# A change to a kernel

A Trainium2 kernel in raw Bass. Each change is traced through the code before it is run; then its result is given, and at the end why.

## The inputs

From the reference program:

~~~python
D_MODEL = 2048
BATCH = 1
SEQ = 256
DEPTH = 2
EXPAND = 2
W_MIX = EXPAND * D_MODEL
W_CONV = W_MIX // 2
CONV_GROUPS = 16
CONV_WIDTH = 3
N_RET_HEADS = 8
W_RET = W_MIX - W_CONV
RET_DV = W_RET // N_RET_HEADS
RET_DK = RET_DV // 2
W_QK = N_RET_HEADS * RET_DK
RET_CHUNK = 128
ROPE_THETA = 10000.0
NORM_EPS = 1e-6
W_IN_SPLITS = (W_CONV, W_CONV, W_CONV, W_CONV, W_QK, W_QK, W_RET, W_RET)
W_IN_TOTAL = sum(W_IN_SPLITS)
kernel_name = "hybrid_shortconv_retention_parallel_heads"
_drawn_inputs = setup_inputs
def setup_inputs(seed: int = 0) -> dict:
    key = jax.random.key(seed)
    ks = jax.random.split(key, 12)
    f32 = jnp.float32
    x = jax.random.normal(ks[0], (BATCH, SEQ, D_MODEL), f32)
    c = jax.random.normal(ks[1], (BATCH, D_MODEL), f32)
    offset = jax.random.randint(ks[2], (BATCH, 1), 0, 1024, dtype=jnp.int32)
    positions = jnp.arange(SEQ, dtype=jnp.int32)[None, :] + offset
    norm_pre = 1.0 + 0.05 * jax.random.normal(ks[3], (DEPTH, D_MODEL), f32)
    norm_post = 1.0 + 0.05 * jax.random.normal(ks[4], (DEPTH, D_MODEL), f32)
    w_ada = 0.1 * D_MODEL ** -0.5 * jax.random.normal(ks[5], (DEPTH, D_MODEL, 3 * D_MODEL), f32)
    b_ada = 0.01 * jax.random.normal(ks[6], (DEPTH, 3 * D_MODEL), f32)
    w_in = D_MODEL ** -0.5 * jax.random.normal(ks[7], (DEPTH, D_MODEL, W_IN_TOTAL), f32)
    conv_w = CONV_WIDTH ** -0.5 * jax.random.normal(ks[8], (DEPTH, CONV_WIDTH, W_CONV), f32)
    gn_gain = 1.0 + 0.05 * jax.random.normal(ks[9], (DEPTH, W_RET), f32)
    w_out = W_MIX ** -0.5 * jax.random.normal(ks[10], (DEPTH, W_MIX, D_MODEL), f32)
    return {"x": x, "c": c, "positions": positions, "norm_pre": norm_pre, "norm_post": norm_post,
            "w_ada": w_ada, "b_ada": b_ada, "w_in": w_in, "conv_w": conv_w,
            "gn_gain": gn_gain, "w_out": w_out}
def setup_inputs(seed=0):
    import zlib
    import numpy as np
    out = dict(_drawn_inputs(seed))
    spreads = {}
    factors = {'norm_pre': 6.423, 'norm_post': 8.0, 'b_ada': 3.971, 'gn_gain': 200.0}
    for name, (base, spread) in spreads.items():
        noise = np.random.default_rng([zlib.crc32(name.encode()), seed]).standard_normal(out[name].shape)
        drawn = base * np.exp(spread * noise) if base else spread * noise
        out[name] = __import__('jax').numpy.asarray(drawn.astype(out[name].dtype))
    for name, factor in factors.items():
        out[name] = (out[name] * factor).astype(out[name].dtype)
    return out
~~~

## The kernel

This version passes the check below. Parts that the changes do not touch are left out, as marked.

~~~python
import math
from contextlib import ExitStack
import numpy as np
import concourse.bass as bass
from concourse import mybir
F32 = mybir.dt.float32
F32R = mybir.dt.float32r
I32 = mybir.dt.int32
ALU = mybir.AluOpType
ACT = mybir.ActivationFunctionType
P = 128
D = 2048
S = 256
LAYERS = 2
KT = D // P
NT = S // P
W_CONV = 2048
HEADS = 8
DK, DV = 128, 256
W_QK = HEADS * DK
CONV_K = 3
EPS = 1e-6
COL_GB, COL_GC, COL_U, COL_G = 0, W_CONV, 2 * W_CONV, 3 * W_CONV
COL_Q = 4 * W_CONV
COL_V = COL_Q + 2 * W_QK
COL_GR = COL_V + HEADS * DV
BLK = 512
TILES = BLK // P
CK = 4
GROUPS = KT // CK
SLOTS = 4
QK, VV, GC, UU, GB, GG, GR = range(7)
BLOCKS = 7
TURNS = 4
CH_TURN = BLOCKS * GROUPS
CH_OUT = (2 * D // (CK * P)) * (D // BLK)
OUT_CH = 2 * D // (CK * P)
CH_LAYER = TURNS * CH_TURN + CH_OUT
POOL_G = 3
LEAD = 4
COL = 32
ADA_START = 8
ADA_TURN = (3, 1)
Z_TURN = 26
Z_OUT = D // P
Z_LAYER = TURNS * Z_TURN + Z_OUT
LO_TURN = 24
LO_LAYER = TURNS * LO_TURN + Z_OUT
PRM_B, PRM_PRE, PRM_POST, PRM_GN, PRM_C, PRM_CW = 0, 96, 128, 160, 192, 208
PRM = 304
def ada_before(layer):
    n = ADA_TURN[layer] * GROUPS
    at = [0] * (CH_TURN + LEAD)
    for i in range(n):
        at[LEAD + 1 + (i * (CH_TURN - LEAD)) // n] += 1
    return at
def mod_points(layer):
    return (GC, GB, GR) if layer == 0 else (GR,)
def build(nc, x, c, positions, norm_pre, norm_post, w_ada, b_ada, w_in, conv_w, gn_gain, w_out,
          consts, decay, out):
    ctx = ExitStack()
    with ctx:
        def sb(name, shape, dt=F32):
            return ctx.enter_context(nc.sbuf_tensor(name, shape, dt))
        def sem(name):
            return ctx.enter_context(nc.semaphore(name))
        xT = sb("xT", [P, KT, S])
        H = sb("H", [P, KT, 2 * S], F32R)
        Y2 = sb("Y2", [P, KT, 2 * S], F32R)
        yr = sb("yr", [P, KT, S])
        stage = sb("stage", [P, SLOTS, CK, BLK])
        w_hi = sb("w_hi", [P, 4, 2, BLK], F32R)
        w_lo = sb("w_lo", [P, 4, 2, BLK], F32R)
        bufA = sb("bufA", [P, 4, S])
        bufB = sb("bufB", [P, 4, S])
        bufC = sb("bufC", [P, 4, S])
        cu = sb("cu", [P, 4, S + 2])
# ... lines 78 to 87 left out
        ident = sb("ident", [P, P + 2])
        ones = sb("ones", [P, P])
# ... lines 90 to 94 left out
        ga = sb("ga", [P, KT])
        gp = sb("gp", [P, KT])
        stats = sb("stats", [P, 4, 6])
        mv = sb("mv", [P, 4, 2])
        rs4 = sb("rs4", [P, 4])
        nb4 = sb("nb4", [P, 4])
        warm = sb("warm", [P, 1])
        mhalf = sb("mhalf", [P, 4])
        var_t, rt, tmp_t = (cu[:, t, 2:S + 2] for t in range(3))
        Z = [ctx.enter_context(nc.psum_tensor(f"Z{t}", [P, 2 * S], F32)) for t in range(4)]
        SC = [ctx.enter_context(nc.psum_tensor(f"SC{t}", [P, 2 * S], F32)) for t in range(2)]
        IN = [ctx.enter_context(nc.psum_tensor(f"IN{t}", [P, 2 * S], F32)) for t in range(2)]
        s_par = sem("params_loaded")
        s_x = sem("x_loaded")
        s_pos = sem("positions_loaded")
# ... lines 110 to 142 left out
        s_o = sem("o_squared")
        s_gp = sem("gate_gain_done")
        s_ou = sem("o_gated")
        s_osum = sem("o_summed")
        s_xn = sem("x_new")
        s_xp = sem("x_new_last_group")
        s_rt = sem("o_rstd_done")
        s_xsq = sem("x_squared")
        s_xsum = sem("x_summed")
        s_var = sem("variance_done")
        s_adapart = sem("ada_chunk_multiplied")
        s_sqrt = sem("sqrt_done")
        s_hf = sem("h_done")
        s_h = sem("h_split")
        s_tp = sem("start_transposes")
        s_tpc = sem("start_copied")
        s_cs = sem("c_silu_done")
        s_tab = sem("angle_done")
# ... lines 161 to 164 left out
        s_oc = [sem("out_copied_v"), sem("out_copied_s")]
        s_out = sem("out_stored")
        s_vd = sem("vector_step")
# ... lines 168 to 171 left out
        def hold(eng, name):
            eng.sem_inc(s_held[name], 1)
        class Steps:
            def __init__(self, eng, s):
                self.eng, self.s, self.n, self.turn, self.per = eng, s, 0, None, 0
            def then(self, ins):
                ins.then_inc(self.s, 1)
                self.n += 1
                self.last = self.n if self.turn is None else self.n + self.turn * self.per
            def wait(self):
                self.eng.wait_ge(self.s, self.last)
            def loop(self, turn, per):
                self.turn, self.per, self.at = turn, per, self.n
            def end(self, turns):
                assert self.n - self.at == self.per, (self.n - self.at, self.per)
                self.n += self.per * (turns - 1)
                self.turn = None
        def stage_pos(layer, j, w):
            base = ADA_START * GROUPS
            for earlier in range(layer):
                base += TURNS * (CH_TURN + ADA_TURN[earlier] * GROUPS) + CH_OUT
            return base + w + sum(ada_before(layer)[:w + 1]) + j * (CH_TURN + ADA_TURN[layer] * GROUPS)
        def out_pos(layer, nb, w):
            return stage_pos(layer, TURNS, 0) + OUT_CH * nb + w
        def ck(layer, j, w):
            return CH_LAYER * layer + w + j * CH_TURN
        def ck_out(layer, nb, w):
            return CH_LAYER * layer + TURNS * CH_TURN + w + nb * OUT_CH
        def z_at(layer, j, b):
            return 4 + Z_LAYER * layer + 4 * b - (2 if b > VV else 0) + j * Z_TURN
        def zlo_at(layer, j, b):
            return LO_LAYER * layer + 4 * b - (4 if b > VV else 0) + j * LO_TURN
        def z_out(layer, nb):
            return 4 + Z_LAYER * layer + TURNS * Z_TURN + nb * 4
        def zlo_out(layer, nb):
            return LO_LAYER * layer + TURNS * LO_TURN + nb * 4
        def ada_no(layer, j, m):
            return ADA_START + (TURNS * ADA_TURN[0] if layer else 0) + m + j * ADA_TURN[layer]
        def ada_bank(b):
            return SC[1] if b == GC else IN[1]
        ADA_WHAT = (((0, 2), (1, 1), (1, 0)), ((1, 2),))
        @block.sync
        def _(sp):
            def load(slot, pos, dst, src, first=False):
                if not first:
                    sp.wait_ge(s_used, pos - SLOTS + 1)
                    hold(sp, "sp")
                sp.dma_start(dst, src).then_inc(s_stage[slot], 16)
            def rows(w, kc):
                return w[kc * CK * P:(kc + 1) * CK * P, :].rearrange("(a p) n -> p a n", p=P)
            sp.dma_start(ident[:, :], consts).then_inc(s_par, 16)
            pr = yr[:, :, :].rearrange("p t s -> p (t s)")
            for l in range(LAYERS):
# ... lines 225 to 230 left out
                sp.dma_start(bufA[48 * l:48 * l + 48, 2, 0:P],
                             conv_w[l, :, :].rearrange("k (r q) -> (k r) q", q=P)).then_inc(s_par, 16)
            sp.dma_start(bufA[96:112, 1, 0:P], c[0, :].rearrange("(r q) -> r q", q=P)).then_inc(s_par, 16)
            pos = 0
            for g in range(GROUPS):
# ... lines 236 to 287 left out
            for g in range(GROUPS):
                for i in range(NT):
                    sp.wait_ge(s_oc[i], g + 1)
                    sp.dma_start(out[0, i * P:(i + 1) * P, g * BLK:(g + 1) * BLK],
                                 stage[:, i, g, :]).then_inc(s_out, 16)
            sp.wait_ge(s_out, 16 * GROUPS * NT)
        @block.scalar
        def _(act):
            def split(slot, value, w, n, block=GROUPS):
                parity = w % 2
                act.wait_ge(s_stage[slot], value)
                for h in range(2):
                    act.wait_ge(s_pe, 4 * n + (4 if h or w % block == 1 else 2))
                    nc.scalar.copy(w_hi[:, 2 * parity + h, :, :],
                                   stage[:, slot, 2 * h:2 * h + 2, :]).then_inc(s_hi, 1)
            def z_low(pe, t, zlo, z):
                act.wait_ge(s_pe, pe)
                act.wait_ge(s_z, z)
                nc.scalar.copy(lo_sb[:, t % 2, :], Z[t][:, S:2 * S]).then_inc(s_zlo, 1)
            def ada_hi(k):
                act.wait_ge(s_acc, k + 1)
                act.wait_ge(s_mm, k)
                nc.scalar.copy(acc_hi[:, :], acc[:, :]).then_inc(s_ahi, 1)
            def sqrt(k):
                act.wait_ge(s_var, k)
                nc.scalar.activation(rt, var_t, ACT.Sqrt).then_inc(s_sqrt, 1)
            def x_squares(base, k):
                for g in range(GROUPS):
                    if k and g == POOL_G:
                        act.wait_ge(s_xp, k)
                    else:
                        act.wait_ge(s_xn, base + g + 1)
                    if g >= 2:
                        act.wait_ge(s_xsum, KT * k + 4 * (g - 1))
                    nc.scalar.activation((bufA, bufB)[g % 2][:, :, :], xT[:, 4 * g:4 * g + 4, :],
                                         ACT.Square).then_inc(s_xsq, 1)
            def h_hi(g, n):
                act.wait_ge(s_hf, n)
                nc.scalar.copy(H[:, 4 * g:4 * g + 4, 0:S], (bufA, bufB)[g % 2][:, :, :]).then_inc(s_yhi, 1)
            act.dma_start(bufC[:, 0, :].bitcast(I32),
                          positions.rearrange("a s -> (a s)").partition_broadcast(P)).then_inc(s_pos, 16)
# ... lines 329 to 331 left out
            for g in range(GROUPS):
                for i in range(2):
                    act.wait_ge(s_tp, 3 + 2 * g + i + 1)
                    nc.scalar.copy(xT[:, 4 * g + 2 * i:4 * g + 2 * i + 2, :],
                                   (SC, IN)[g % 2][i][:, :].rearrange("p (t s) -> p t s", t=2)).then_inc(s_xc, 1)
            act.wait_ge(s_xc, 2 * GROUPS)
            act.sem_inc(s_xn, GROUPS)
            def first_split(l, w):
                p = stage_pos(l, 0, w)
                act.wait_ge(s_k[w], 16 * ((TURNS + 1) * l + 1))
                split(p % SLOTS, 16 * (p // SLOTS + 1), w, ck(l, 0, w))
            x_squares(0, 0)
            ada_hi(0)
            ada_hi(1)
            sqrt(1)
            h_hi(0, 1)
            act.wait_ge(s_tab, 1)
            nc.scalar.activation(sin_t[:, :], bufC[:, 1, :], ACT.Sin).then_inc(s_sin, 1)
            nc.scalar.activation(cos_t[:, :], bufC[:, 1, :], ACT.Sin, scale=0.5).then_inc(s_sin, 1)
            for g in range(1, GROUPS):
                ada_hi(2 * g)
# ... lines 353 to 356 left out
            for l in range(LAYERS):
# ... lines 358 to 404 left out
                def out_block(nb, first=False, last=False):
                    for w in range(LEAD if first else 1, OUT_CH + (0 if last else 1)):
                        pos = out_pos(l, 0, w)
                        split(w % SLOTS, nb * (16 * OUT_CH // SLOTS) + 16 * (pos // SLOTS + 1), w,
                              ck_out(l, nb, w), OUT_CH)
                        if first and w < LEAD + GROUPS:
                            if w == LEAD:
                                act.wait_ge(s_pe, 8 + 4 * ck_out(l, 0, 0))
                                act.wait_ge(s_yr, 4 + 4 * TURNS * (l + 1))
                            q = 4 * (w - LEAD)
                            nc.scalar.copy(H[:, q:q + 4, 0:S], yr[:, q:q + 4, :]).then_inc(s_yhi, 1)
                    if not last:
                        out_z(nb, first)
                def out_z(nb, first=False):
                    for t in range(TILES):
                        z_low(8 + 4 * ck_out(l, nb, OUT_CH - 1) + t + 1, t, 0, z_out(l, nb) + max(0, t - 1))
                    if not first or l:
                        act.wait_ge(s_osum, KT * l + 4 * nb)
                    for t in range(TILES):
                        act.wait_ge(s_z, z_out(l, nb) + t + 1)
                        nc.scalar.activation(bufA[:, t, :], yr[:, bass.ds(nb * 4 + t, 1), :].rearrange("p o s -> p (o s)"),
                                             ACT.Square).then_inc(s_o, 1)
                    act.wait_ge(s_gp, l + 1)
                    act.wait_ge(s_o, KT * l + nb * 4 + 4)
                    for t in range(TILES):
                        o = yr[:, bass.ds(nb * 4 + t, 1), :].rearrange("p o s -> p (o s)")
                        nc.scalar.activation(o, o, ACT.Copy, scale=gp[:, bass.ds(nb * 4 + t, 1)]).then_inc(s_ou, 1)
                out_block(0, first=True)
                with act.Fori(1, 3) as nb:
                    out_block(nb)
                out_block(3, last=True)
                nc.scalar.activation(warm[:, :], ones[:, 0:1], ACT.Sqrt)
                if l < LAYERS - 1:
                    first_split(l + 1, 0)
                    out_z(3)
                    first_split(l + 1, 1)
                else:
                    out_z(3)
                sqrt(2 * l + 2)
                if l < LAYERS - 1:
                    x_squares(GROUPS + POOL_G * l, l + 1)
                    sqrt(2 * l + 3)
            for g in range(GROUPS):
                act.wait_ge(s_ot, 2 * g + 2)
                nc.scalar.copy(stage[:, 1, g, :], (SC, IN)[g % 2][1][:, :]).then_inc(s_oc[1], 1)
        @block.vector
        def _(dve):
            me = Steps(dve, s_vd)
            V = nc.vector
            def split(slot, parity, n, rest=None):
                for h in range(2):
                    dve.wait_ge(s_hi, 2 * n + h + 1)
                    ins = V.tensor_tensor(w_lo[:, 2 * parity + h, :, :], stage[:, slot, 2 * h:2 * h + 2, :],
                                          w_hi[:, 2 * parity + h, :, :].bitcast(F32), ALU.subtract)
                    ins.then_inc(s_lo, 1)
                if rest:
                    rest()
                dve.wait_ge(s_lo, 2 * n + 2)
                used(2 if rest else 1)
            def ada_chunk(slot, value, kc, first, part):
                if part[0] == 0:
                    dve.wait_ge(s_stage[slot], value)
                for a in part:
# ... lines 468 to 471 left out
                    else:
                        me.wait()
                        ins = V.scalar_tensor_tensor(acc[:, :], w, c_silu[:, k:k + 1], acc[:, :],
                                                     ALU.mult, ALU.add)
                    me.then(ins)
                me.wait()
            def ada_low(k):
                dve.wait_ge(s_ahi, k + 1)
                V.tensor_tensor(acc_lo[:, :], acc[:, :], acc_hi[:, :].bitcast(F32), ALU.subtract).then_inc(s_alo, 1)
            def used(count=1):
                dve.sem_inc(s_used, count)
            def mods(k, col, bank):
                dve.wait_ge(s_mm, k + 1)
                V.tensor_tensor(mod[:, bass.ds(col, 4)], ada_bank(bank)[:, 0:8:2], prm[:, bass.ds(col, 4)], ALU.add)\
                    .then_inc(s_mod, 1)
            def z_out_of(t, zlo, dst):
                dve.wait_ge(s_zlo, zlo)
                V.tensor_tensor(dst, Z[t][:, 0:S], lo_sb[:, t % 2, :], ALU.add).then_inc(s_z, 1)
            def variance(sources, start=True):
                for i, src in enumerate(sources):
                    if i == 0 and start:
                        ins = V.tensor_scalar(var_t, src, 1.0 / D, EPS, ALU.mult, ALU.add)
                    else:
                        me.wait()
                        ins = V.scalar_tensor_tensor(var_t, src, 1.0 / D, var_t, ALU.mult, ALU.add)
                    me.then(ins)
                me.wait()
            def rstd(k):
                dve.sem_inc(s_var, 1)
                dve.wait_ge(s_sqrt, k)
                me.then(V.reciprocal(rt, rt))
                me.wait()
                me.then(V.scalar_tensor_tensor(tmp_t, rt, -0.5, rt, ALU.mult, ALU.mult))
                me.wait()
                me.then(V.tensor_tensor(tmp_t, tmp_t, var_t, ALU.mult))
                me.wait()
                me.then(V.scalar_tensor_tensor(rt, tmp_t, 1.5, rt, ALU.add, ALU.mult))
                me.wait()
            def rt4():
                return rt.rearrange("p (o s) -> p o s", o=1).broadcast_to([P, 4, S])
            def h_group(l, g, n):
                buf = (bufA, bufB)[g % 2]
                me.then(V.scalar_tensor_tensor(ga[:, 4 * g:4 * g + 4], mod[:, 48 * l + KT + 4 * g:48 * l + KT + 4 * g + 4],
                                               1.0, prm[:, PRM_PRE + KT * l + 4 * g:PRM_PRE + KT * l + 4 * g + 4],
                                               ALU.add, ALU.mult))
                me.then(V.tensor_tensor(buf[:, :, :], xT[:, 4 * g:4 * g + 4, :], rt4(), ALU.mult))
                me.wait()
                for t in range(4):
                    k = 4 * g + t
                    ins = V.tensor_scalar(buf[:, t, :], buf[:, t, :], ga[:, k:k + 1],
                                          mod[:, 48 * l + k:48 * l + k + 1], ALU.mult, ALU.add)
                    me.then(ins)
                me.wait()
                dve.sem_inc(s_hf, 1)
                dve.wait_ge(s_yhi, n)
                V.tensor_tensor(H[:, 4 * g:4 * g + 4, S:2 * S], buf[:, :, :],
                                H[:, 4 * g:4 * g + 4, 0:S].bitcast(F32), ALU.subtract).then_inc(s_h, 1)
            V.memset(ones[:, :], 1.0).then_inc(s_tpc, 1)
            me.then(V.memset(cu[:, :, 0:2], 0.0))
            me.then(V.memset(ones_r[:, :].bitcast(F32), 1.0))
            dve.sem_inc(s_used, ADA_START * GROUPS)
            me.then(V.memset(c_cols[:, :, :], 0.0))
            me.wait()
            dve.sem_inc(s_tpc, 1)
            dve.sem_inc(s_z, 4)
# ... lines 537 to 545 left out
            for k in range(ADA_START):
                g, part = k // 2, 1 - k % 2
                dve.wait_ge(s_adapart, GROUPS * (k + 1))
                V.tensor_copy(acc[:, :], Z[2 + k % 2][:, :]).then_inc(s_acc, 1)
                ada_low(k)
                mods(k, KT * part + 4 * g, 1)
                if k == 1:
                    dve.wait_ge(s_xsum, KT)
                    variance([SC[0][:, 0:S]])
                    rstd(1)
                if k == ADA_START - 1:
                    split(stage_pos(0, 0, 0) % SLOTS, 0, ck(0, 0, 0))
                if part == 0:
                    dve.wait_ge(s_mod, k + 1)
                    h_group(0, g, g + 1)
            for l in range(LAYERS):
# ... lines 562 to 566 left out
                with dve.Fori(0, TURNS) as j:
                    me.loop(j, PER_TURN[l])
                    seen = 0
                    for w in range(LEAD, CH_TURN + LEAD):
# ... lines 571 to 620 left out
                        for k in (k for k in range(CONV_K) if CONV_STEPS[k] == (b, late)):
# ... lines 622 to 633 left out
                            if k < CONV_K - 1:
                                me.wait()
                            else:
                                ins.then_inc(s_cv, 1)
                        if (b, late) == (GG, 2):
                            dve.wait_ge(s_sg, TURNS * l + 1 + j)
                            dve.wait_ge(s_cg, TURNS * l + 1 + j)
                            V.tensor_tensor(bufC[:, :, :], bufC[:, :, :], bufA[:, :, :], ALU.mult).then_inc(s_y, 1)
                        if b in mod_points(l) and late == 1:
                            m = mod_points(l).index(b)
# ... lines 644 to 646 left out
                def out_block(nb, first=False, last=False):
                    for w in range(LEAD if first else 1, OUT_CH + (0 if last and l == LAYERS - 1 else 1)):
                        split(w % SLOTS, w % 2, ck_out(l, nb, w))
                        if first and w < LEAD + GROUPS:
                            q = 4 * (w - LEAD)
                            dve.wait_ge(s_yhi, yhi0 + TURNS + w - LEAD + 1)
                            V.tensor_tensor(H[:, q:q + 4, S:2 * S], yr[:, q:q + 4, :],
                                            H[:, q:q + 4, 0:S].bitcast(F32), ALU.subtract).then_inc(s_hr, 1)
                        if last and w == OUT_CH - 2:
                            dve.wait_ge(s_osum, KT * l + 12)
                            variance([IN[0][:, 0:S], IN[0][:, S:2 * S], IN[1][:, 0:S]])
                    for t in range(TILES):
                        z_out_of(t, zlo_out(l, nb) + t + 1,
                                 yr[:, bass.ds(nb * 4 + t, 1), :].rearrange("p o s -> p (o s)"))
                dve.wait_ge(s_mod, ada_no(l, TURNS, 0))
                V.tensor_tensor(gp[:, :], mod[:, 48 * l + 2 * KT:48 * l + 3 * KT],
                                prm[:, PRM_POST + KT * l:PRM_POST + KT * l + KT], ALU.mult).then_inc(s_gp, 1)
                dve.wait_ge(s_yr, 4 + 4 * TURNS * (l + 1))
                out_block(0, first=True)
                with dve.Fori(1, 3) as nb:
                    out_block(nb)
                out_block(3, last=True)
                dve.wait_ge(s_osum, KT * (l + 1))
                variance([IN[1][:, S:2 * S]], start=False)
                rstd(2 * l + 2)
                dve.sem_inc(s_rt, 1)
                for g in range(POOL_G):
                    dve.wait_ge(s_ou, KT * l + 4 * g + 4)
                    me.then(V.tensor_tensor(yr[:, 4 * g:4 * g + 4, :], yr[:, 4 * g:4 * g + 4, :], rt4(), ALU.mult))
                    me.wait()
                    V.tensor_tensor(xT[:, 4 * g:4 * g + 4, :], yr[:, 4 * g:4 * g + 4, :], xT[:, 4 * g:4 * g + 4, :],
                                    ALU.add).then_inc(s_xn, 1)
                if l < LAYERS - 1:
                    split(stage_pos(l + 1, 0, 1) % SLOTS, 1, ck(l + 1, 0, 1))
                    dve.wait_ge(s_xsum, KT * (l + 2))
                    variance([SC[0][:, 0:S]])
                    rstd(2 * l + 3)
                    for g in range(GROUPS):
                        h_group(l + 1, g, yhi0 + TURNS + GROUPS + g + 1)
            for g in range(GROUPS):
                dve.wait_ge(s_ot, 2 * g + 1)
                V.tensor_copy(stage[:, 0, g, :], (SC, IN)[g % 2][0][:, :]).then_inc(s_oc[0], 1)
        @block.gpsimd
        def _(pool):
            me = Steps(pool, s_pd)
            G = nc.gpsimd
            def step(ins):
                me.then(ins)
                me.wait()
            step(G.memset(mhalf[:, :], -0.5))
            ang, u, n = bufC[:, 1, :], bufC[:, 2, :], bufC[:, 3, :]
            pool.wait_ge(s_pos, 16)
            pool.wait_ge(s_par, 16 * 12)
            step(G.tensor_copy(u, bufC[:, 0, :].bitcast(I32)))
            step(G.tensor_scalar(ang, u, ident[:, P:P + 1], None, ALU.mult))
            turn = 2 * math.pi
# ... lines 703 to 711 left out
                    step(G.tensor_scalar(u, n, part * scale, None, ALU.mult))
                    step(G.tensor_tensor(ang, ang, u, ALU.subtract))
            edge = float(np.nextafter(np.float32(math.pi), np.float32(0)))
            step(G.tensor_scalar(ang, ang, edge, None, ALU.min))
            step(G.tensor_scalar(ang, ang, -edge, None, ALU.max))
            pool.sem_inc(s_tab, 1)
            pool.wait_ge(s_sin, 2)
            step(G.tensor_tensor(cos_t[:, :], cos_t[:, :], cos_t[:, :], ALU.mult))
            step(G.tensor_scalar(cos_t[:, :], cos_t[:, :], -2.0, 1.0, ALU.mult, ALU.add))
            step(G.tensor_scalar(sin_t[:, :], sin_t[:, :], ident[:, P + 1:P + 2], None, ALU.mult))
            def all4(t):
                return t[:, :].rearrange("p (o s) -> p o s", o=1).broadcast_to([P, 4, S])
            for l in range(LAYERS):
                with pool.Fori(0, TURNS) as j:
                    me.loop(j, 5)
                    pool.wait_ge(s_z, z_at(l, j, VV))
                    me.then(G.tensor_tensor(bufC[:, :, :], bufA[:, :, :], all4(cos_t), ALU.mult))
                    pool.wait_ge(s_swap, 2 * TURNS * l + 2 + 2 * j)
                    me.then(G.tensor_tensor(bufB[:, :, :], bufB[:, :, :], all4(sin_t), ALU.mult))
                    me.wait()
                    G.tensor_tensor(bufC[:, :, :], bufC[:, :, :], bufB[:, :, :], ALU.add).then_inc(s_rope, 1)
                    pool.wait_ge(s_mv, TURNS * l + 1 + j)
                    hold(pool, "pool")
                    me.then(G.tensor_scalar(rs4[:, :], mv[:, :, 1], EPS, None, ALU.add))
                    me.wait()
                    me.then(G.tensor_tensor(rs4[:, :], rs4[:, :], mhalf[:, :], ALU.pow))
                    me.then(G.tensor_scalar(nb4[:, :], mv[:, :, 0], -1.0, None, ALU.mult))
                    me.wait()
                    G.tensor_tensor(nb4[:, :], nb4[:, :], rs4[:, :], ALU.mult).then_inc(s_rs, 1)
                    pool.wait_ge(s_z, z_at(l, j, GB))
                    G.tensor_tensor(cu[:, :, 2:S + 2], bufA[:, :, :], bufB[:, :, :], ALU.mult).then_inc(s_cu, 1)
                    pool.wait_ge(s_cv, TURNS * l + 1 + j)
                    G.tensor_tensor(bufC[:, :, :], bufC[:, :, :], bufB[:, :, :], ALU.mult).then_inc(s_cg, 1)
                    me.end(TURNS)
                last = slice(4 * POOL_G, 4 * POOL_G + 4)
                pool.wait_ge(s_ou, KT * (l + 1))
                pool.wait_ge(s_rt, l + 1)
                step(G.tensor_tensor(yr[:, last, :], yr[:, last, :],
                                     rt.rearrange("p (o s) -> p o s", o=1).broadcast_to([P, 4, S]), ALU.mult))
                G.tensor_tensor(xT[:, last, :], yr[:, last, :], xT[:, last, :], ALU.add).then_inc(s_xp, 1)
        @block.tensor
        def _(pe):
            T = nc.tensor
            I = ident[:, 0:P]
            def order(tiles, last):
                if last:
                    return [(t, a) for t in range(tiles) for a in range(CK)]
                return [(t, 2 * h + a) for h in range(2) for t in range(tiles) for a in range(2)]
            def chunk(parity, n, kc, rhs, z, nk=GROUPS, ready=None):
                for t, a in order(TILES, kc == nk - 1):
                    if kc == 0 and a == 0:
# ... lines 763 to 797 left out
            def ada_sum(k, b):
                pe.wait_ge(s_alo, k + 1)
                for t in range(TILES):
                    T.matmul(ada_bank(b)[:, 2 * t:2 * t + 2], acc_hi[:, t * P:(t + 1) * P], ones_r[:, :], start=True, stop=False)
                    ins = T.matmul(ada_bank(b)[:, 2 * t:2 * t + 2], acc_lo[:, t * P:(t + 1) * P], ones_r[:, :], start=False, stop=True)
                ins.then_inc(s_mm, 1)
            def x_sum(k):
                for g in range(GROUPS):
                    pe.wait_ge(s_xsq, GROUPS * k + g + 1)
                    for t in range(4):
                        T.matmul(SC[0][:, 0:S], ones[:, :], (bufA, bufB)[g % 2][:, t, :], start=g == 0 and t == 0,
                                 stop=g == 3 and t == 3).then_inc(s_xsum, 1)
            pe.wait_ge(s_par, 16 * 12)
            for i, n in enumerate((96, 112, 96)):
                T.transpose(Z[i][:, 0:n], bufA[0:n, i, 0:P], ident[0:n, 0:n]).then_inc(s_tp, 1)
            def x_transposes():
                pe.wait_ge(s_x, 32)
                rows = yr[:, :, :].rearrange("p t s -> p (t s)")
                for g in range(GROUPS):
                    if g >= 2:
                        pe.wait_ge(s_xc, 2 * (g - 1))
                    for i in range(2):
                        for q in range(2):
                            for tok in range(NT):
                                col = tok * D + (4 * g + 2 * i + q) * P
                                ins = T.transpose((SC, IN)[g % 2][i][:, q * S + tok * P:q * S + (tok + 1) * P],
                                                  rows[:, col:col + P], I)
                        ins.then_inc(s_tp, 1)
# ... lines 826 to 828 left out
            for k in range(ADA_START):
                if k >= 2:
                    pe.wait_ge(s_acc, k - 1)
                for kc in range(GROUPS):
                    pe.wait_ge(s_stage[kc], 16 * (k + 1))
                    for a in range(CK):
                        ins = T.matmul(Z[2 + k % 2][COL * a:COL * (a + 1), :], c_cols[:, CK * kc + a, :], stage[:, kc, a, :],
                                       start=kc == 0, stop=kc == GROUPS - 1)
                    ins.then_inc(s_adapart, 1)
                if k == 0:
                    x_transposes()
                if k == 1:
                    x_sum(0)
                if k:
                    if k > 1:
                        pe.wait_ge(s_mod, k - 1)
# ... lines 845 to 847 left out
            for l in range(LAYERS):
# ... lines 849 to 884 left out
                                ins.then_inc(s_tr, 1)
                        if b in mod_points(l):
                            ada_sum(ada_no(l, j, mod_points(l).index(b)), b)
                def o_sum(nb):
                    pe.wait_ge(s_o, KT * l + 4 + 4 * nb)
                    for t in range(4):
                        dst = (IN[nb // 2][:, (nb % 2) * S:(nb % 2 + 1) * S])
                        T.matmul(dst, ones[:, :], bufA[:, t, :], start=t == 0, stop=t == 3).then_inc(s_osum, 1)
                def src(k):
                    return Y2[:, k, :] if k < KT else H[:, k - KT, :]
                for nb in range(D // BLK):
                    for w in range(OUT_CH):
                        if nb == 0:
                            if w < GROUPS:
# ... lines 899 to 901 left out
                        chunk(w % 2, ck_out(l, nb, w), w, src, lambda t: z_out(l, nb) - 4 + t + 1, nk=OUT_CH)
                        if w == 1 and nb:
                            if nb == 1:
                                pe.wait_ge(s_mod, ada_no(l, TURNS, 0))
                            o_sum(nb - 1)
                o_sum(D // BLK - 1)
                if l < LAYERS - 1:
                    x_sum(l + 1)
            for g in range(GROUPS):
                if g == POOL_G:
                    pe.wait_ge(s_xp, LAYERS)
                else:
                    pe.wait_ge(s_xn, GROUPS + POOL_G * (LAYERS - 1) + g + 1)
                if g >= 2:
                    pe.wait_ge(s_oc[0], g - 1)
                    pe.wait_ge(s_oc[1], g - 1)
                for i in range(NT):
                    for t in range(4):
                        ins = T.transpose((SC, IN)[g % 2][i][:, t * P:(t + 1) * P],
                                          xT[:, 4 * g + t, i * P:(i + 1) * P], I)
                    ins.then_inc(s_ot, 1)
PER_TURN = [ADA_TURN[l] * GROUPS * CK + 4 + (CONV_K - 1) * TILES for l in range(LAYERS)]
FRONT = 1
CONV_STEPS = ((UU, 2), (GB, 0), (GB, 2))
def constants():
    half = DK // 2
    f = (np.float32(10000.0) ** (-np.arange(half, dtype=np.float32) / np.float32(half))).astype(np.float32)
    cst = np.zeros((P, P + 2), np.float32)
    cst[:, :P] = np.eye(P, dtype=np.float32)
    cst[:, P] = np.concatenate([f, f])
    cst[:, P + 1] = np.concatenate([-np.ones(half), np.ones(half)])
    gamma = 1.0 - 2.0 ** (-5.0 - np.arange(HEADS))
    diff = np.arange(S)[None, :] - np.arange(P)[:, None]
    dec = np.where(diff[None] >= 0, gamma[:, None, None] ** np.maximum(diff, 0)[None], 0.0) * DK ** -0.5
    dec = dec.reshape(TURNS, 2, P, S).transpose(0, 2, 1, 3)
    dec = np.concatenate([dec, dec[:1]])
    return cst, np.ascontiguousarray(dec.astype(np.float32))
_INS = ["x", "c", "positions", "norm_pre", "norm_post", "w_ada", "b_ada", "w_in", "conv_w", "gn_gain", "w_out"]
def kernel(**inputs):
# ... lines 941 to 944 left out
    for name in _INS:
        a = np.ascontiguousarray(inputs[name])
        arrays[f"in_{name}"] = a
        args.append(nc.dram_tensor(f"in_{name}", a.shape, mybir.dt.from_np(a.dtype), kind="ExternalInput").ap())
    for name, a in zip(("consts", "decay"), constants()):
        arrays[name] = a
        args.append(nc.dram_tensor(name, a.shape, F32, kind="ExternalInput").ap())
    args.append(nc.dram_tensor("out", (1, S, D), F32, kind="ExternalOutput").ap())
# ... lines 953 to 956 left out
~~~

## The check

Each version is built for the chip and then run in the instruction-level simulator with its race detector on. The run must end, and the outputs must be finite and agree with the reference within bounds. A version can fail by a data race, a semaphore race, a deadlock, NaN or inf, wrong values, a read of memory that it has not written, or a refusal by the build. The simulator fills memory that was never written with NaN and refuses most reads of bytes that still belong to an earlier tile.

## Change 1, to the kernel above

~~~diff
--- before.py
+++ after.py
@@ -98,9 +98,10 @@
         mv = sb("mv", [P, 4, 2])
         rs4 = sb("rs4", [P, 4])
         nb4 = sb("nb4", [P, 4])
-        warm = sb("warm", [P, 1])
+        var2 = sb("var2", [P, NT])
+        rs2 = sb("rs2", [P, NT])
         mhalf = sb("mhalf", [P, 4])
-        var_t, rt, tmp_t = (cu[:, t, 2:S + 2] for t in range(3))
+        diag, rt_sb = (cu[:, t, 2:S + 2] for t in range(2))
         Z = [ctx.enter_context(nc.psum_tensor(f"Z{t}", [P, 2 * S], F32)) for t in range(4)]
         SC = [ctx.enter_context(nc.psum_tensor(f"SC{t}", [P, 2 * S], F32)) for t in range(2)]
         IN = [ctx.enter_context(nc.psum_tensor(f"IN{t}", [P, 2 * S], F32)) for t in range(2)]
@@ -146,12 +147,14 @@
         s_osum = sem("o_summed")
         s_xn = sem("x_new")
         s_xp = sem("x_new_last_group")
-        s_rt = sem("o_rstd_done")
+        s_rtsb = sem("o_rstd_copied")
         s_xsq = sem("x_squared")
         s_xsum = sem("x_summed")
         s_var = sem("variance_done")
         s_adapart = sem("ada_chunk_multiplied")
-        s_sqrt = sem("sqrt_done")
+        s_pow = sem("rstd_done")
+        s_diag = sem("rstd_on_diagonals")
+        s_rt = sem("rstd_spread")
         s_hf = sem("h_done")
         s_h = sem("h_split")
         s_tp = sem("start_transposes")
@@ -308,9 +311,6 @@
                 act.wait_ge(s_acc, k + 1)
                 act.wait_ge(s_mm, k)
                 nc.scalar.copy(acc_hi[:, :], acc[:, :]).then_inc(s_ahi, 1)
-            def sqrt(k):
-                act.wait_ge(s_var, k)
-                nc.scalar.activation(rt, var_t, ACT.Sqrt).then_inc(s_sqrt, 1)
             def x_squares(base, k):
                 for g in range(GROUPS):
                     if k and g == POOL_G:
@@ -343,7 +343,6 @@
             x_squares(0, 0)
             ada_hi(0)
             ada_hi(1)
-            sqrt(1)
             h_hi(0, 1)
             act.wait_ge(s_tab, 1)
             nc.scalar.activation(sin_t[:, :], bufC[:, 1, :], ACT.Sin).then_inc(s_sin, 1)
@@ -433,17 +432,16 @@
                 with act.Fori(1, 3) as nb:
                     out_block(nb)
                 out_block(3, last=True)
-                nc.scalar.activation(warm[:, :], ones[:, 0:1], ACT.Sqrt)
                 if l < LAYERS - 1:
                     first_split(l + 1, 0)
                     out_z(3)
                     first_split(l + 1, 1)
                 else:
                     out_z(3)
-                sqrt(2 * l + 2)
+                act.wait_ge(s_rt, 2 * l + 2)
+                nc.scalar.copy(rt_sb, IN[0][:, S:2 * S]).then_inc(s_rtsb, 1)
                 if l < LAYERS - 1:
                     x_squares(GROUPS + POOL_G * l, l + 1)
-                    sqrt(2 * l + 3)
             for g in range(GROUPS):
                 act.wait_ge(s_ot, 2 * g + 2)
                 nc.scalar.copy(stage[:, 1, g, :], (SC, IN)[g % 2][1][:, :]).then_inc(s_oc[1], 1)
@@ -487,34 +485,24 @@
             def z_out_of(t, zlo, dst):
                 dve.wait_ge(s_zlo, zlo)
                 V.tensor_tensor(dst, Z[t][:, 0:S], lo_sb[:, t % 2, :], ALU.add).then_inc(s_z, 1)
-            def variance(sources, start=True):
-                for i, src in enumerate(sources):
-                    if i == 0 and start:
-                        ins = V.tensor_scalar(var_t, src, 1.0 / D, EPS, ALU.mult, ALU.add)
-                    else:
-                        me.wait()
-                        ins = V.scalar_tensor_tensor(var_t, src, 1.0 / D, var_t, ALU.mult, ALU.add)
-                    me.then(ins)
+            def rstd(k, banks):
+                for i in range(NT):
+                    me.then(V.tensor_scalar(var2[:, i:i + 1], banks[i][:, 0:1], 1.0 / D, EPS, ALU.mult, ALU.add))
                 me.wait()
-            def rstd(k):
                 dve.sem_inc(s_var, 1)
-                dve.wait_ge(s_sqrt, k)
-                me.then(V.reciprocal(rt, rt))
-                me.wait()
-                me.then(V.scalar_tensor_tensor(tmp_t, rt, -0.5, rt, ALU.mult, ALU.mult))
-                me.wait()
-                me.then(V.tensor_tensor(tmp_t, tmp_t, var_t, ALU.mult))
-                me.wait()
-                me.then(V.scalar_tensor_tensor(rt, tmp_t, 1.5, rt, ALU.add, ALU.mult))
-                me.wait()
-            def rt4():
-                return rt.rearrange("p (o s) -> p o s", o=1).broadcast_to([P, 4, S])
+                dve.wait_ge(s_pow, k)
+                for i in range(NT):
+                    ins = V.tensor_scalar(diag[:, i * P:(i + 1) * P], ident[:, 0:P], rs2[:, i:i + 1], None, ALU.mult)
+                ins.then_inc(s_diag, 1)
+                dve.wait_ge(s_rt, k)
+            def spread(bank):
+                return bank[:, S:2 * S].rearrange("p (o s) -> p o s", o=1).broadcast_to([P, 4, S])
             def h_group(l, g, n):
                 buf = (bufA, bufB)[g % 2]
                 me.then(V.scalar_tensor_tensor(ga[:, 4 * g:4 * g + 4], mod[:, 48 * l + KT + 4 * g:48 * l + KT + 4 * g + 4],
                                                1.0, prm[:, PRM_PRE + KT * l + 4 * g:PRM_PRE + KT * l + 4 * g + 4],
                                                ALU.add, ALU.mult))
-                me.then(V.tensor_tensor(buf[:, :, :], xT[:, 4 * g:4 * g + 4, :], rt4(), ALU.mult))
+                me.then(V.tensor_tensor(buf[:, :, :], xT[:, 4 * g:4 * g + 4, :], spread(SC[0]), ALU.mult))
                 me.wait()
                 for t in range(4):
                     k = 4 * g + t
@@ -551,8 +539,7 @@
                 mods(k, KT * part + 4 * g, 1)
                 if k == 1:
                     dve.wait_ge(s_xsum, KT)
-                    variance([SC[0][:, 0:S]])
-                    rstd(1)
+                    rstd(1, SC)
                 if k == ADA_START - 1:
                     split(stage_pos(0, 0, 0) % SLOTS, 0, ck(0, 0, 0))
                 if part == 0:
@@ -652,9 +639,6 @@
                             dve.wait_ge(s_yhi, yhi0 + TURNS + w - LEAD + 1)
                             V.tensor_tensor(H[:, q:q + 4, S:2 * S], yr[:, q:q + 4, :],
                                             H[:, q:q + 4, 0:S].bitcast(F32), ALU.subtract).then_inc(s_hr, 1)
-                        if last and w == OUT_CH - 2:
-                            dve.wait_ge(s_osum, KT * l + 12)
-                            variance([IN[0][:, 0:S], IN[0][:, S:2 * S], IN[1][:, 0:S]])
                     for t in range(TILES):
                         z_out_of(t, zlo_out(l, nb) + t + 1,
                                  yr[:, bass.ds(nb * 4 + t, 1), :].rearrange("p o s -> p (o s)"))
@@ -667,20 +651,17 @@
                     out_block(nb)
                 out_block(3, last=True)
                 dve.wait_ge(s_osum, KT * (l + 1))
-                variance([IN[1][:, S:2 * S]], start=False)
-                rstd(2 * l + 2)
-                dve.sem_inc(s_rt, 1)
+                rstd(2 * l + 2, IN)
                 for g in range(POOL_G):
                     dve.wait_ge(s_ou, KT * l + 4 * g + 4)
-                    me.then(V.tensor_tensor(yr[:, 4 * g:4 * g + 4, :], yr[:, 4 * g:4 * g + 4, :], rt4(), ALU.mult))
+                    me.then(V.tensor_tensor(yr[:, 4 * g:4 * g + 4, :], yr[:, 4 * g:4 * g + 4, :], spread(IN[0]), ALU.mult))
                     me.wait()
                     V.tensor_tensor(xT[:, 4 * g:4 * g + 4, :], yr[:, 4 * g:4 * g + 4, :], xT[:, 4 * g:4 * g + 4, :],
                                     ALU.add).then_inc(s_xn, 1)
                 if l < LAYERS - 1:
                     split(stage_pos(l + 1, 0, 1) % SLOTS, 1, ck(l + 1, 0, 1))
                     dve.wait_ge(s_xsum, KT * (l + 2))
-                    variance([SC[0][:, 0:S]])
-                    rstd(2 * l + 3)
+                    rstd(2 * l + 3, SC)
                     for g in range(GROUPS):
                         h_group(l + 1, g, yhi0 + TURNS + GROUPS + g + 1)
             for g in range(GROUPS):
@@ -693,6 +674,9 @@
             def step(ins):
                 me.then(ins)
                 me.wait()
+            def rstd(k):
+                pool.wait_ge(s_var, k)
+                G.tensor_tensor(rs2[:, :], var2[:, :], mhalf[:, 0:NT], ALU.pow).then_inc(s_pow, 1)
             step(G.memset(mhalf[:, :], -0.5))
             ang, u, n = bufC[:, 1, :], bufC[:, 2, :], bufC[:, 3, :]
             pool.wait_ge(s_pos, 16)
@@ -715,6 +699,7 @@
             step(G.tensor_scalar(ang, ang, edge, None, ALU.min))
             step(G.tensor_scalar(ang, ang, -edge, None, ALU.max))
             pool.sem_inc(s_tab, 1)
+            rstd(1)
             pool.wait_ge(s_sin, 2)
             step(G.tensor_tensor(cos_t[:, :], cos_t[:, :], cos_t[:, :], ALU.mult))
             step(G.tensor_scalar(cos_t[:, :], cos_t[:, :], -2.0, 1.0, ALU.mult, ALU.add))
@@ -743,12 +728,15 @@
                     pool.wait_ge(s_cv, TURNS * l + 1 + j)
                     G.tensor_tensor(bufC[:, :, :], bufC[:, :, :], bufB[:, :, :], ALU.mult).then_inc(s_cg, 1)
                     me.end(TURNS)
+                rstd(2 * l + 2)
                 last = slice(4 * POOL_G, 4 * POOL_G + 4)
                 pool.wait_ge(s_ou, KT * (l + 1))
-                pool.wait_ge(s_rt, l + 1)
+                pool.wait_ge(s_rtsb, l + 1)
                 step(G.tensor_tensor(yr[:, last, :], yr[:, last, :],
-                                     rt.rearrange("p (o s) -> p o s", o=1).broadcast_to([P, 4, S]), ALU.mult))
+                                     rt_sb.rearrange("p (o s) -> p o s", o=1).broadcast_to([P, 4, S]), ALU.mult))
                 G.tensor_tensor(xT[:, last, :], yr[:, last, :], xT[:, last, :], ALU.add).then_inc(s_xp, 1)
+                if l < LAYERS - 1:
+                    rstd(2 * l + 3)
         @block.tensor
         def _(pe):
             T = nc.tensor
@@ -801,12 +789,18 @@
                     T.matmul(ada_bank(b)[:, 2 * t:2 * t + 2], acc_hi[:, t * P:(t + 1) * P], ones_r[:, :], start=True, stop=False)
                     ins = T.matmul(ada_bank(b)[:, 2 * t:2 * t + 2], acc_lo[:, t * P:(t + 1) * P], ones_r[:, :], start=False, stop=True)
                 ins.then_inc(s_mm, 1)
+            def square_sums(banks, squares, t, first, last, done):
+                for i in range(NT):
+                    ins = T.matmul(banks[i][:, 0:1], squares[:, t, i * P:(i + 1) * P], ones[:, 0:1], start=first, stop=last)
+                ins.then_inc(done, 1)
+            def spread(k, bank):
+                pe.wait_ge(s_diag, k)
+                T.matmul(bank[:, S:2 * S], ones[:, :], diag, start=True, stop=True).then_inc(s_rt, 1)
             def x_sum(k):
                 for g in range(GROUPS):
                     pe.wait_ge(s_xsq, GROUPS * k + g + 1)
                     for t in range(4):
-                        T.matmul(SC[0][:, 0:S], ones[:, :], (bufA, bufB)[g % 2][:, t, :], start=g == 0 and t == 0,
-                                 stop=g == 3 and t == 3).then_inc(s_xsum, 1)
+                        square_sums(SC, (bufA, bufB)[g % 2], t, g == 0 and t == 0, g == 3 and t == 3, s_xsum)
             pe.wait_ge(s_par, 16 * 12)
             for i, n in enumerate((96, 112, 96)):
                 T.transpose(Z[i][:, 0:n], bufA[0:n, i, 0:P], ident[0:n, 0:n]).then_inc(s_tp, 1)
@@ -835,6 +829,8 @@
                         ins = T.matmul(Z[2 + k % 2][COL * a:COL * (a + 1), :], c_cols[:, CK * kc + a, :], stage[:, kc, a, :],
                                        start=kc == 0, stop=kc == GROUPS - 1)
                     ins.then_inc(s_adapart, 1)
+                    if (k, kc) == (3, 0):
+                        spread(1, SC[0])
                 if k == 0:
                     x_transposes()
                 if k == 1:
@@ -888,8 +884,7 @@
                 def o_sum(nb):
                     pe.wait_ge(s_o, KT * l + 4 + 4 * nb)
                     for t in range(4):
-                        dst = (IN[nb // 2][:, (nb % 2) * S:(nb % 2 + 1) * S])
-                        T.matmul(dst, ones[:, :], bufA[:, t, :], start=t == 0, stop=t == 3).then_inc(s_osum, 1)
+                        square_sums(IN, bufA, t, nb == 0 and t == 0, nb == 3 and t == 3, s_osum)
                 def src(k):
                     return Y2[:, k, :] if k < KT else H[:, k - KT, :]
                 for nb in range(D // BLK):
@@ -905,8 +900,10 @@
                                 pe.wait_ge(s_mod, ada_no(l, TURNS, 0))
                             o_sum(nb - 1)
                 o_sum(D // BLK - 1)
+                spread(2 * l + 2, IN[0])
                 if l < LAYERS - 1:
                     x_sum(l + 1)
+                    spread(2 * l + 3, SC[0])
             for g in range(GROUPS):
                 if g == POOL_G:
                     pe.wait_ge(s_xp, LAYERS)
@@ -921,7 +918,7 @@
                                           xT[:, 4 * g + t, i * P:(i + 1) * P], I)
                     ins.then_inc(s_ot, 1)
 PER_TURN = [ADA_TURN[l] * GROUPS * CK + 4 + (CONV_K - 1) * TILES for l in range(LAYERS)]
-FRONT = 1
+FRONT = 3
 CONV_STEPS = ((UU, 2), (GB, 0), (GB, 2))
 def constants():
     half = DK // 2
~~~

### Trace

1. The diff, hunk by hunk.
   - Buffers: `warm` goes; `var2`, `rs2` [P, 2] arrive. `var_t, rt, tmp_t` become `diag, rt_sb`, in `cu[:, 0:2, 2:S + 2]`.
   - Semaphores: `s_sqrt` goes, `s_rt` is reused for PE, and `s_rtsb`, `s_pow`, `s_diag` are added.
   - ScalarE: `sqrt` and its calls go; a copy of `IN[0][:, S:2 * S]` to `rt_sb` arrives.
   - VectorE: `variance` and the Newton step go; `rstd(k, banks)` reads column 0 of two banks. `spread(bank)` reads PSUM in `h_group` and the post-norm multiply.
   - GpSimd: `rstd(k)` by `ALU.pow`; the last group uses `rt_sb`.
   - PE: `square_sums` into column 0 of SC or IN; `spread` into columns 256:512; calls at (3, 0), after `o_sum` and after `x_sum`.
   - `FRONT` goes from 1 to 3.

2. Is the arithmetic right? `T.matmul(banks[i][:, 0:1], squares[:, t, i * P:(i + 1) * P], ones[:, 0:1], ...)` contracts 128 features and gives [128 tokens, 1]. Over 16 tiles this is the square sum of each token. `var2` is sum/2048 + EPS, and `rs2` is its power -0.5. `diag` puts `rs2[p, i]` on the diagonal of block i; `ones.T @ diag` puts token q's factor in column q on every partition. Shapes [128, 256] agree with `spread(bank)`.

3. Are operands legal and written first? GpSimd touches only SBUF: `var2`, `rs2`, `mhalf`, `rt_sb`. `mhalf` is set by `step(G.memset(mhalf[:, :], -0.5))` before `rstd(1)`. `ones` is the older memset, and `ident` arrives under `s_par`. Both blocks of `diag` are written before the spread; only the second increments `s_diag`. The Trainium skill's PSUM page calls VectorE's queue strict FIFO, but that is a queue statement. The VectorE page adds that the next operation normally starts after the eight-stage pipe empties, though a start gap is not a visibility fence. This item is kept as a small uncertainty rather than a finding.

4. Does an open accumulation get cleared by another start? `x_sum` starts once in each of SC[0], SC[1] at g=0, t=0 and stops at g=3, t=3. `o_sum` starts once in each IN bank at nb=0 and continues through nb=3. `o_sum(0)` runs inside nb=1, after `pe.wait_ge(s_mod, ada_no(l, TURNS, 0))`, so the last modulation read of IN[1] is over. `spread` also starts in IN[0] or SC[0], clearing that bank's written bits, but it waits for `s_diag`, which follows VectorE's reads of both completed sums. Data in column 0 is no longer needed.

5. Does the start deadlock? VectorE at k=1 has already incremented `s_acc` to 2, so PE's k=3 wait, `s_acc >= 2`, passes. Its `mods(1)` needs `s_mm >= 2`; the call sits in partly left out lines around PE's k=2, and the passing order already supplies it before k=3. `rstd(1, SC)` raises `s_var` to 1. GpSimd reaches `rstd(1)` after the angle steps, which need only `s_pos` and `s_par`, and raises `s_pow`. VectorE then raises `s_diag`, and PE takes `spread(1, SC[0])` after chunk (3, 0). ScalarE's `h_hi(0, 1)` precedes its `s_tab` wait, but GpSimd raised `s_tab` before `rstd(1)`. No cycle appears.

6. Are the small buffers reused safely? `var2` for k+1 is written only after VectorE passed `s_pow >= k`. `rs2` for k+1 is written after `s_var >= k+1`, which follows VectorE's `s_rt >= k` wait, hence the `diag` writes. `diag` is rewritten only after that same wait, so PE's read is over. The next layer's `cu` write waits for `z_at(1, 0, GB)`, produced by VectorE after `s_rt >= 3`. These close.

7. Who reads IN[0] after `spread(2 * l + 2, IN[0])`? VectorE leaves `dve.wait_ge(s_rt, k)` and multiplies by `spread(IN[0])` for g=0, 1, 2. ScalarE leaves `act.wait_ge(s_rt, 2 * l + 2)` and copies the same columns. Does a later wait separate them? VectorE's `s_ou` waits need 4, 8, 12 beyond the layer base, all supplied before ScalarE reaches this copy. Only GpSimd waits on `s_rtsb`. Thus two engines may read one bank in the same quadrants at once; the Trainium skill's PSUM page says even read against read collides. Whether this simulator reports read pairs is not settled by the printed lines.

8. When is IN[0] overwritten? For l=0, PE's next work is `x_sum(1)` and `spread(3, SC[0])`, in SC. Layer 1's use of IN comes after `h_group` has run on VectorE, so VectorE's three reads are past.
   For l=1 the final transposes follow at once. The counts of `s_xn` are: 4 at the start, 3 from layer 0 (7), then 8, 9, 10 from layer 1's g=0, 1, 2. PE waits `GROUPS + POOL_G * (LAYERS - 1) + g + 1`, which is 8 for g=0 and 9 for g=1.
   At g=0 the destination is SC[0], SC[1], harmless. At g=1 it is `(SC, IN)[1]`, so IN[0] with t=0..3 covers columns 0:512, including 256:512.

9. Is VectorE finished with IN[0] when `s_xn` is 9? That count is raised by g=1's add into `xT`. VectorE next issues g=2's multiply, `yr[:, 8:12, :]` times `spread(IN[0])`. PE has no wait for count 10 until g=2, and the `s_oc` waits begin only at `if g >= 2`. PE's g=1 write and VectorE's g=2 read of IN[0][:, 256:512] are therefore unordered. Formerly `rt` was in SBUF and this early transpose was harmless; the move to PSUM removed that separation.

10. Does ScalarE's copy have the same exposure? It raises `s_rtsb`, seen by GpSimd, whose `s_xp` PE awaits only at g=3. At g=1 PE's write is unordered against that copy too, a second missing edge on IN[0].

11. Remaining places. The SC[0] spread for layer 0 is read through k=7, while startup modulation sums use IN[1]; SC is not rewritten there. `ada_chunk`, `chunk` and `kernel` are partly left out, and the use of `FRONT` is in unseen lines; no weight is placed on it. Semaphores grow by two.

12. Ranking: the certain fault is the missing order between the final transposes for g=1 into IN[0] and VectorE's g=2 read of `spread(IN[0])`, joined by ScalarE's copy. The earlier ScalarE and VectorE read pair on that bank is of the same kind. Stale or overwritten values could follow, but the race detector should stop first. The forecast is a data race.

Verdict before the run: it fails with a data race (chance of passing: 4 in 100).

### Result

The version failed with a data race.

~~~text
PsumBankConflict: PSUM bank conflict (core 0): DVE READ(IN0) and the earlier Activation READ(IN0) both use PSUM bank 6, partitions 0-31, and nothing orders them: the earlier instruction is Activation instruction #526 and engine DVE is only synchronized with Activation instructions through #519.
Prior Instruction I-2093 : ACT TensorCopy wait:S[rstd_spread]>=2 out=[dt.float32@cu_set+260:[[1032, 128], [1, 256]]] in=[dt.float32@IN0_set+256:[[512, 128], [1, 256]]]  update:S[o_rstd_copied]++1
Current Instruction I-4496 : DVE TensorTensor wait:S[o_gated]>=4 out=[dt.float32@yr_set:[[4096, 128], [1, 1024]]] in=[dt.float32@yr_set:[[4096, 128], [1, 1024]], dt.float32@IN0_set+256:[[512, 128], [0, 4], [1, 256]]] op=AluOpType.mult  update:S[vector_step]++1
~~~

## Trying a fix

Step 7 found it: Activation #526 copies `IN[0]` (bank 6), while DVE, synchronized only through #519, multiplies from it. Making VectorE wait for `s_rtsb` and read `rt_sb` also closes steps 9 and 10, because `s_xn` then follows the only remaining read of the spread.

~~~diff
--- before.py
+++ after.py
@@ -653,7 +653,9 @@
                 dve.wait_ge(s_osum, KT * (l + 1))
                 rstd(2 * l + 2, IN)
+                dve.wait_ge(s_rtsb, l + 1)
                 for g in range(POOL_G):
                     dve.wait_ge(s_ou, KT * l + 4 * g + 4)
-                    me.then(V.tensor_tensor(yr[:, 4 * g:4 * g + 4, :], yr[:, 4 * g:4 * g + 4, :], spread(IN[0]), ALU.mult))
+                    me.then(V.tensor_tensor(yr[:, 4 * g:4 * g + 4, :], yr[:, 4 * g:4 * g + 4, :],
+                                            rt_sb.rearrange("p (o s) -> p o s", o=1).broadcast_to([P, 4, S]), ALU.mult))
                     me.wait()
                     V.tensor_tensor(xT[:, 4 * g:4 * g + 4, :], yr[:, 4 * g:4 * g + 4, :], xT[:, 4 * g:4 * g + 4, :],
~~~

ScalarE reaches the copy after `s_rt`, which needs nothing behind the new VectorE wait, so no cycle forms. The copy becomes the only reader of the spread in `IN[0]`, and every layer-1 `s_xn` increment follows it, ordering the final transposes. `rt_sb` is shared read-only with GpSimd, and later `cu` writes follow VectorE's work. The remaining risk is a second fault in layer 1 or in the left-out lines using `FRONT`; it weighs modestly. Chance of passing: 87 in 100.

The patched version passed the check.

The run confirms that `dve.wait_ge(s_rtsb, l + 1)` with `rt_sb` as the factor clears the reported pair, and no second fault was reported. No run tested the wait or the operand alone, and the patched version was not run on a chip. The patch cures the fault, but gives up VectorE's direct read of the spread in the post-norm multiply and its overlap with ScalarE's copy.

## Why change 1 failed

The rule, in the Trainium skill's PSUM page and in the message, is that two engines may not use one bank and quadrant unordered, reads included. Before the change the factor `rt` lay in SBUF, so its readers shared no bank.

A chip would be harmed when the reads overlap: the page measured ScalarE-read with VectorE-read raising `PSUM_COLLISION`, with mostly wrong data.

The trace in hindsight. Step 7 decided it: it has the reported pair, the shared release and the useless `s_ou` waits. Its doubt, whether read pairs are reported, is settled by the message.

Step 12 ranks the wrong pair first: the waits of 2 and 4 in the message belong to layer 0, before the final transposes.

Steps 8 to 10 recount correctly (7 after layer 0, then 8, 9, 10; PE waits for 9 at g=1). That second fault was never seen in a run. The patched version lacks it: VectorE's multiplies no longer read `IN[0]`, and the layer-1 increments of `s_xn` come after its wait for ScalarE's copy.

Step 5 rests partly on left-out lines for `s_mm`.

To carry over. When an operand moves from SBUF to PSUM, list every engine that uses its bank and find what orders each pair of accesses by different engines in the same quadrant, reads against reads included; then check later writers of the bank for the same.
